# A change to a kernel

A Trainium2 kernel in raw Bass. Each change is traced through the code before it is run; then its result is given, and at the end why.

## The inputs

From the reference program:

~~~python
D_MODEL = 1024
BATCH = 1
SEQ = 256
DEPTH = 2
DEC_BATCH = 8
DEC_SEQ = 1
PAST_LEN = 1024
PAGE_SIZE = 128
N_EVEN = (DEPTH + 1) // 2
N_ODD = DEPTH // 2
MIX_WIDTH = D_MODEL
CONV_CH = MIX_WIDTH // 2
CONV_GROUPS = 8
CONV_W = 3
SGU_CH = MIX_WIDTH // 2
SGU_GROUPS = 4
SGU_GROUP_CH = SGU_CH // SGU_GROUPS
CHUNK = 128
N_HEADS = 16
HEAD_DIM = MIX_WIDTH // N_HEADS
N_KV_HEADS = 4
GROUP = N_HEADS // N_KV_HEADS
ROPE_DIM = HEAD_DIM // 4
ROPE_THETA = 500000.0
IDX_HEADS = 8
IDX_DIM = 64
IDX_ROPE_DIM = IDX_DIM // 4
TOPK_MAX = 256
Q_BLOCK = 64
D_FF = 256 * ((8 * D_MODEL // 3 + 255) // 256)
N_EXPERTS = 8
TOP_K = 2
D_EXPERT = D_MODEL
ALPHA = (2 * DEPTH) ** 0.25
BETA = (8 * DEPTH) ** -0.25
LN_EPS = 1e-5
EVEN_IN = 3 * CONV_CH + 2 * SGU_CH
EVEN_SPLITS = [CONV_CH, 2 * CONV_CH, 3 * CONV_CH, 3 * CONV_CH + SGU_CH]
Q_END = N_HEADS * HEAD_DIM
K_END = Q_END + N_KV_HEADS * HEAD_DIM
V_END = K_END + N_KV_HEADS * HEAD_DIM
QI_END = V_END + IDX_HEADS * IDX_DIM
~~~

The reference program's inputs, by name, type and shape:

~~~text
x_prompt: float32 [1, 256, 1024]
x_sample: float32 [8, 1, 1024]
cache_k: float32 [1, 80, 128, 4, 64]
cache_v: float32 [1, 80, 128, 4, 64]
cache_kidx: float32 [1, 80, 128, 64]
state_conv: float32 [1, 8, 2, 512]
page_table: int32 [8, 8]
ln1_g: float32 [2, 1024]
ln1_b: float32 [2, 1024]
ln2_g: float32 [2, 1024]
ln2_b: float32 [2, 1024]
w_in_even: float32 [1, 1024, 2560]
conv_w: float32 [1, 3, 512]
sgu_ln_g: float32 [1, 512]
sgu_ln_b: float32 [1, 512]
sgu_w: float32 [1, 4, 128, 128]
sgu_b: float32 [1, 4, 128]
w_out_even: float32 [1, 1024, 1024]
ffn_w1: float32 [1, 1024, 2816]
ffn_w3: float32 [1, 1024, 2816]
ffn_w2: float32 [1, 2816, 1024]
w_in_odd: float32 [1, 1024, 2120]
w_out_odd: float32 [1, 1024, 1024]
router_w: float32 [1, 1024, 8]
router_b: float32 [1, 8]
moe_w1: float32 [1, 8, 1024, 1024]
moe_w3: float32 [1, 8, 1024, 1024]
moe_w2: float32 [1, 8, 1024, 1024]
~~~

## The kernel

This version passes the check below. Parts that the changes do not touch are left out, as marked.

~~~python
from contextlib import ExitStack
import numpy as np
import concourse.bass as bass
from concourse import mybir
F32 = mybir.dt.float32
I32 = mybir.dt.int32
U32 = mybir.dt.uint32
ALU = mybir.AluOpType
ACT = mybir.ActivationFunctionType
AX = mybir.AxisListType.X
P = 128
D = 1024
KD = D // P
TP, TS = 256, 8
T = TP + TS
# ... lines 16 to 19 left out
CAP = 96
WIDE = 128
ROUNDS = -(-(TP + TS) // CAP)
MAXP = NE + 2 * (TP + TS) // CAP
# ... lines 24 to 34 left out
V_LN1G, V_LN1B, V_LN2G, V_LN2B, V_SG, V_SB, V_CW, NVEC = 0, 16, 32, 48, 64, 68, 72, 84
QI, KI, KK, VV, QQ = 0, 4, 5, 7, 9
ROPED = [QI, QI + 1, QI + 2, QI + 3, KI, KK, KK + 1] + [QQ + c for c in range(KD)]
class Count:
    def __init__(self, sem):
        self.sem, self.base, self.k, self.phase = sem, 0, 0, 0
    def inc(self, ins, by=1):
        ins.then_inc(self.sem, by)
        self.k += by
        return self.base + self.k
    def enter(self, i, per):
        self.start, self.per = self.base + self.k, per
        self.base, self.k, self.phase = self.start + i * per, 0, self.start
    def leave(self, n):
        assert self.k == self.per, (self.k, self.per)
        self.base, self.k = 0, self.start + n * self.per
        self.phase = 0
def build(nc, x_prompt, x_sample, cache_k, cache_v, cache_kidx, state_conv, page_table,
# ... lines 53 to 57 left out
    with ctx:
# ... lines 59 to 61 left out
        def sem(name):
            return ctx.enter_context(nc.semaphore(name))
# ... lines 64 to 78 left out
        vec = sb("vec", [P, NVEC])
# ... lines 80 to 119 left out
        iotac = sb("iotac", [P, CAP])
# ... lines 121 to 124 left out
        ident = square[:, 0, :]
        rot = square[:, 1, :]
        swap = square[:, 2, :]
        before = square[:, 3, :]
        all1 = square[:, 4, :]
        ps = [ctx.enter_context(nc.psum_tensor(f"ps{i}", [P, 512], F32)) for i in range(8)]
# ... lines 131 to 146 left out
        S = [scr[:, 2048 + 1024 * i:3072 + 1024 * i].rearrange("p (u h s) -> p u h s", u=2, h=2) for i in range(2)]
# ... lines 148 to 175 left out
        xrow = flat(hT)[:, 0:3072].rearrange("p (t d) -> p t d", t=3)
        xgT = flat(hT)[:, 3072:4096]
        hTs = flat(hT)[:, 4096:5120].rearrange("p (t h q) -> p t h q", t=4, h=2)
        hmid = flat(yT)[:, 1024:2048].rearrange("p (t n) -> p t n", t=4)
        xg = flat(rw)[:, 0:D]
        orow = flat(yT)[:, 0:1024].rearrange("p (t n) -> p t n", t=4)
        sel = scr[:, 0:3 * CAP].rearrange("p (t s) -> p t s", t=3)
# ... lines 183 to 198 left out
        silug = silu[:].rearrange("p a t -> p (a t)")[:, 0:512].rearrange("p (a n) -> p a n", a=2)
        sgb = flat(hT)[:, 0:512].rearrange("p (g i) -> p g i", g=4)
        def slab(s, k, n):
            return slot[s][:, 0:k * n].rearrange("p (k n) -> p k n", k=k)
        consts_in, even_in, idx_in = sem("consts_in"), sem("even_in"), sem("idx_in")
        ident_in, xs_in, x_in = sem("ident_in"), sem("xs_in"), [sem(f"x_in{t}") for t in range(2)]
        first_in = sem("first_in")
        xs_t, xs_copied = sem("xs_t"), sem("xs_copied")
        slab_in = [sem(f"slab_in{s}") for s in range(NSLOT)]
        pool_consts, causal_w = sem("pool_consts"), sem("causal_w")
        group_done = sem("group_done")
        group_free = sem("group_free")
        silu_done = sem("silu_done")
        even_t, even_tc = sem("even_t"), sem("even_tc")
        sq_done = sem("sq_done")
        strips_done, part_done, rg_done = sem("strips_done"), sem("part_done"), sem("rg_done")
        fold_done, hid_done, biased = sem("fold_done"), sem("hid_done"), sem("biased")
        strip_ready = sem("strip_ready")
        stats_done, var_done, std_done = sem("stats_done"), sem("var_done"), sem("std_done")
        centred, x_ready = sem("centred"), sem("x_ready")
        vt_done, vt_copied = sem("vt_done"), sem("vt_copied")
        z_done, z_t, z_copied = sem("z_done"), sem("z_t"), sem("z_copied")
        rot_done, roped, cosd = sem("rot_done"), sem("roped"), sem("cosd")
        tok_t, tok_copied = sem("tok_t"), sem("tok_copied")
        dots_done, rel_done, rel_used = sem("dots_done"), sem("rel_done"), sem("rel_used")
        sc_clear = sem("sc_clear")
        lg_done, lg_read, exp_done = sem("lg_done"), sem("lg_read"), sem("exp_done")
        on_done, ot_done, own_done, own_read = sem("on_done"), sem("ot_done"), sem("own_done"), sem("own_read")
        pt_done, pt_copied, o_done, o_copied = sem("pt_done"), sem("pt_copied"), sem("o_done"), sem("o_copied")
        idx_done, mask_in, kiw_in = sem("idx_done"), sem("mask_in"), sem("kiw_in")
        ki_in, ki_t, ki_copied = sem("ki_in"), sem("ki_t"), sem("ki_copied")
        wrow_done, prep_done, qi_ready, wm_done = sem("wrow_done"), sem("prep_done"), sem("qi_ready"), sem("wm_done")
        sdots_done, srel_done, sscore_done, x_copied = sem("sdots_done"), sem("srel_done"), sem("sscore_done"), sem("x_copied")
        ge_done, tally_done, key_read = sem("ge_done"), sem("tally_done"), sem("key_read")
        qw_done = sem("qw_done")
        k_in = [[sem(f"k_in{i}{j}") for j in range(4)] for i in range(2)]
        v_in = [sem(f"v_in{i}") for i in range(2)]
        k_t, k_copied, k_mm = sem("k_t"), sem("k_copied"), sem("k_mm")
        smax_done, sexp_done = sem("smax_done"), sem("sexp_done")
        spt_done, spt_copied, sv_done, om_done = sem("spt_done"), sem("spt_copied"), sem("sv_done"), sem("om_done")
        so_t, so_done = sem("so_t"), sem("so_done")
        route_in, route_done, gate_e = sem("route_in"), sem("route_done"), sem("gate_e")
        xt_t, xt_copied, rows_stored = sem("xt_t"), sem("xt_copied"), sem("rows_stored")
        passes_stored = sem("passes_stored")
        wr_ready, wr_t, wr_copied = sem("wr_ready"), sem("wr_t"), sem("wr_copied")
# ... lines 244 to 250 stand in the diff
        gated, h_done, h_t, h_copied, o_free = sem("gated"), sem("h_done"), sem("h_t"), sem("h_copied"), sem("o_free")
        res_in = [sem(f"res_in{t}") for t in range(3)]
        zeros_ready, rows_cleared = sem("zeros_ready"), sem("rows_cleared")
        fvar, fstd, final_ready = sem("fvar"), sem("fstd"), sem("final_ready")
        even_stored, state_stored, kv_stored, y_stored = (
            sem("even_stored"), sem("state_stored"), sem("kv_stored"), sem("y_stored"))
        dchain, tchain = sem("dchain"), sem("tchain")
        block = ctx.enter_context(nc.Block())
        S_EIN, S_EOUT, S_UP, S_UPLAST = (0, 1, 2, 3, 4), (5, 0), (1, 2, 3, 4, 5), 0
        S_DOWN, S_OIN, S_OOUT = (1, 2, 3, 4), (5, None, 1, 2, 3), (4, 5)
        EIN_ORDER = (4, 1, 2, 3, 0)
        TURN = (4, 5, 7)
        G_EIN = KD // 2
        MIX_ORDER = ((0, 0), (1, 0), (0, 1), (1, 1), (1, 2), (0, 2), (1, 3), (0, 3))
        G_MIX = G_EIN + 16
        G_EOUT = G_MIX + 8
        G_UP = G_EOUT + KD
        G_DOWN = G_UP + 2 * KF
        G_OIN = G_DOWN + KD
        G_OOUT = G_OIN + 18
        kdim = "(k p) n -> p k n"
        THIN = 64
        def tiles_at(i):
            return (0, 3, 5, 7, 11, 13)[i] if isinstance(i, int) else 3 * i - 2
        def rows_at(i):
            return CAP * i if isinstance(i, int) and i < 4 else CAP * i + WIDE - CAP
        def moe_slab(s):
            if s < 4:
                return slot[s][:, :].rearrange("p (k w n) -> p k w n", k=2, w=2)
            return slab(s, 4, D)
        def up_views(s):
            v = slot[s][:, :].rearrange("p (w k n) -> p w k n", w=2, k=KD)
            return v[:, 0], v[:, 1]
        @block.sync
        def _(sp):
            last = [None] * NSLOT
            def slot_free(s, value):
                if last[s] is not None:
                    sp.wait_ge(group_done, last[s])
                last[s] = value
            def load(s, dst, src):
                sp.dma_start(dst, src).then_inc(slab_in[s], 16)
            sp.dma_start(ident, c_square[0]).then_inc(ident_in, 16)
            for t in range(2):
                sp.dma_start(xtok[:, t, :], x_prompt[0, P * t:P * t + P, :]).then_inc(x_in[t], 16)
# ... lines 296 to 388 left out
            def next_expert(i):
                e = sp.value_load(qlist[0:1, i:i + 1] if isinstance(i, int) else qlist[0:1, bass.ds(i, 1)],
# ... lines 391 to 414 left out
        def _(pool):
            pool.memset(ones[:], 1.0 / D).then_inc(pool_consts, 1)
            pool.memset(one8[:], 1.0).then_inc(pool_consts, 1)
            pool.iota(iota24[:], pattern=[[0, 3], [1, 8]], base=0, channel_multiplier=0,
                      allow_small_or_imprecise_dtypes=True).then_inc(pool_consts, 1)
            pool.iota(iotac[:], pattern=[[1, CAP]], base=1, channel_multiplier=0,
# ... lines 421 to 439 left out
            pool.affine_select(out=wsr, in_=wsr, pattern=[[0, 4], [-1, P]], compare_op=ALU.is_ge, fill=0.0,
                               base=0, channel_multiplier=1).then_inc(causal_w, 1)
# ... lines 442 to 512 left out
            for t in range(3):
                m = P if t < 2 else 8
                pool.wait_ge(xhat_done, t + 1)
                for k in range(2):
                    pool.indirect_dma_start(out=r_rows, out_offset=bass.IndirectOffsetOnAxis(
                                                ap=rowk[0:m, t, k:k + 1].bitcast(U32), axis=0),
                                            in_=xrow[0:m, t, :], in_offset=None).then_inc(rows_stored, 16)
            pool.wait_ge(rows_stored, 96)
            pool.dma_start(xg[0:CAP], r_rows[CAP:2 * CAP, :]).then_inc(xg_in, 16)
            def rows_of(i, n):
                return r_rows[rows_at(i):rows_at(i) + n, :] if isinstance(i, int) else r_rows[bass.ds(rows_at(i), n), :]
            def one_pass(i, nt, fetch=CAP):
                pool.wait_ge(xq_t, 2 * i + 4)
# ... lines 526 to 549 left out
        def _(pe):
# ... lines 551 to 553 left out
            def arrived(s, by=16):
                loads[s].k += by
                pe.wait_ge(slab_in[s], loads[s].base + loads[s].k)
            def bank():
                g = done.base + done.k
# ... lines 559 to 612 left out
            def turn_rows(c):
# ... lines 614 to 616 left out
                for t in range(3):
                    m = P if t < 2 else 8
                    mm = pe.transpose(ps[TURN[c % 3]][0:m, P * t:P * t + P], rT[:, c, P * t:P * t + m], ident)
# ... lines 620 to 628 left out
            for q in range(4):
                b = bank()
                for t in range(2):
                    if q == 0:
                        pe.wait_ge(x_in[t], 16)
                    for c in range(2):
                        mm = pe.transpose(b[:, 256 * c + P * t:256 * c + P * t + P],
                                          xtok[:, t, 256 * q + P * c:256 * q + P * c + P], ident)
# ... lines 637 to 644 left out
            for n, s in enumerate(S_EIN[0:4]):
# ... lines 646 to 651 left out
                if n == 1:
# ... lines 653 to 660 left out
                    for g in range(4):
                        mm = pe.transpose(ps[7][:, P * g:P * g + P], wsr[:, g, :], ident)
# ... lines 663 to 665 left out
                if n == 3:
                    pe.wait_ge(x_ready, 4)
                    pe.wait_ge(even_tc, 2)
                    for t in range(2):
                        for c in range(4):
                            mm = pe.transpose(ps[6 + t][:, P * c:P * c + P], hT[:, 16 + c, P * t:P * t + P], ident)
# ... lines 672 to 684 left out
            def tails():
                pe.wait_ge(z_done, 1)
                for c in range(4):
                    mm = pe.transpose(ps[6][0:10, P * c:P * c + P], zlast[:, c, :], ident)
                mm.then_inc(z_t, 1)
                for c in range(4):
                    mm = pe.transpose(ps[7][0:8, P * c:P * c + P], hT[:, 16 + c, TP:T], ident)
# ... lines 692 to 704 left out
            def up(s, by=32, first=False):
                arrived(s, by)
                for j in range(2):
                    for a, v in enumerate(up_views(s)):
                        ready = (lambda k: (x_ready, 4 + k + 1)) if first and j == 0 and a == 0 else None
# ... lines 710 to 714 left out
            for n, sl in enumerate(S_UP[1:] + S_UP + (S_UPLAST,)):
                up(sl, first=(n == 0))
# ... lines 717 to 720 left out
            for i in range(2):
                for pair in range(2):
# ... lines 723 to 725 left out
                    for j in range(2):
                        c = 4 * i + 2 * pair + j
                        first = (lambda k: (group_free, G_UP + 2 * k + 2)) if c == 0 else None
                        group(lambda k: slab(pr[k // 11], 11, 256)[:, k % 11, P * j:P * j + P],
                              lambda k: hT[:, k, :], KF, ready=first)
# ... lines 731 to 738 left out
                        for a in range(4):
                            mm = pe.transpose(ps[6 + c % 2][:, P * a:P * a + P], kiraw[:, c, P * a:P * a + P], ident)
# ... lines 741 to 760 left out
            def dots(u):
                t, c0 = u // 2, 2 * (u % 2)
                L = P * (t + 1)
# ... lines 764 to 820 left out
            for i in range(KD):
# ... lines 822 to 834 left out
                if i == 6:
# ... lines 836 to 838 left out
                    for t in range(2):
                        for c in range(4):
                            mm = pe.transpose(ps[5 + t][:, P * c:P * c + P], hT[:, KK + c, P * t:P * t + P], ident)
                    mm.then_inc(tok_t, 1)
                if i == 7:
                    pe.wait_ge(tok_copied, 2)
                    for c in range(4):
                        pe.transpose(ps[5][0:8, P * c:P * c + P], hT[:, KK + c, TP:T], ident)
# ... lines 847 to 852 left out
            def k_unit(n, jj, j):
# ... lines 854 to 858 left out
                for r in range(4):
                    mm = pe.transpose(ps[i % 2][:, P * r:P * r + P],
                                      kraw[n % 2][j][:, 256 * r + P * jj:256 * r + P * jj + P], ident)
# ... lines 862 to 870 left out
            def logits(u):
                t, c0 = u // 4, 2 * (u % 4)
                L = P * (t + 1)
# ... lines 874 to 887 left out
            def probs_t(u, half):
# ... lines 889 to 894 left out
                for c in range(2):
                    for k in range(nb):
                        mm = pe.transpose(ps[6][:, P * (c * nb + k):P * (c * nb + k) + P],
                                          S[u % 2][:, half, c, P * k:P * k + P], ident)
# ... lines 899 to 917 left out
            def heads_t(u):
                pe.wait_ge(on_done, u + 1)
                for c in range(2):
                    mm = pe.transpose(ps[7][:, 256 + P * c:256 + P * c + P], on[u % 2][:, P * c:P * c + P], ident)
# ... lines 922 to 977 left out
            for u in range(4, 8):
# ... lines 979 to 983 left out
                if u == 5:
                    pe.wait_ge(sexp_done, 1)
                    for a in range(2):
                        for r in range(4):
                            mm = pe.transpose(ps[2 + a][:, P * r:P * r + P],
                                              SS[:, 512 * a + P * r:512 * a + P * r + P], ident)
                    mm.then_inc(spt_done, 1)
                if u == 6:
                    pe.wait_ge(spt_copied, 2)
                    pe.transpose(ps[2][0:8, 0:P], SS[:, 1024:1032], ident).then_inc(spt_done, 1)
                if u == 7:
                    sample_values(1)
                values(u, 0)
                values(u, 1)
                if u == 6:
                    pe.wait_ge(spt_copied, 3)
                    sample_values(0)
            for par in range(2):
                pe.wait_ge(om_done, par + 1)
            for j in range(2):
                for par in range(2):
                    mm = pe.matmul(ps[0][:, 32 * j:32 * j + 32], om[par][:, P * j:P * j + P], pickq,
                                   start=(par == 0), stop=(par == 1))
            mm.then_inc(so_t, 1)
            heads_t(7)
            pe.wait_ge(so_done, 1)
            pe.wait_ge(o_copied, 8)
            for n, sl in enumerate(S_OOUT):
                arrived(sl, 64)
                for j in range(4):
                    c = 4 * n + j
                    group(lambda k: slab(sl, KD, 512)[:, k, P * j:P * j + P], y, KD)
                    if c:
                        turn_rows(c - 1)
                    if c == 5:
                        router(0)
            turn_rows(KD - 1)
            router(1).then_inc(l_done, 1)
            pe.wait_ge(l_copied, 1)
            for t in range(3):
                m = P if t < 2 else 8
                mm = pe.matmul(ps[6][0:m, 288 + 8 * t:296 + 8 * t], lsb[:, P * t:P * t + m], comb[:], start=True, stop=True)
            mm.then_inc(route_done, 1)
            def keep_busy(n):
                for _ in range(n):
                    pe.matmul(ps[2][:, 0:2 * P], ident, square[:, 1:3, :].rearrange("p a q -> p (a q)"), start=True, stop=True)
            keep_busy(9)
            pe.wait_ge(chosen, 1)
            for t in range(4):
                m = 8 if t == 2 else P
                out = ps[6][0:m, 320 + 8 * t:328 + 8 * t]
                last = min(t, 2)
                for k in range(last + 1):
                    mk = P if k < 2 else 8
                    w = before if k == t else all1
                    mm = pe.matmul(out, w[0:mk, 0:m], choice[0:mk, 2, k, :], start=(k == 0), stop=(k == last))
            mm.then_inc(counted, 1)
# ... lines 1041 to 1054 stand in the diff
                for a in range(2):
                    for c in range(4):
                        mm = pe.transpose(ps[a][:, cap * c:cap * c + cap], xg[0:cap, P * (4 * a + c):P * (4 * a + c) + P],
                                          square[0:cap, 0, 0:cap])
                    mm.then_inc(xq_t, 1)
            def one_pass(i, nt, after):
                base, cap = tiles_at(i), max(32 * nt, CAP)
                turned = (3, 7, 3) if nt < 4 else (2, 3, 2, 3)
                def hidden_t(t):
                    pe.wait_ge(h_done, base + (t + 1 if nt < 4 else max(t + 1, 3 + t % 2)))
                    if t >= 2:
                        pe.wait_ge(h_copied, base + t - 1)
                    for half in range(2):
                        mm = pe.transpose(ps[turned[t]][:, P * half:P * half + P], hmid[:, t, P * half:P * half + P], ident)
                    mm.then_inc(h_t, 1)
                def down(t, m):
                    if m % 4 == 0:
                        pe.wait_ge(h_copied, base + t + 1)
                    for j in range(4):
                        mm = pe.matmul(ps[4 + t][32 * j:32 * j + 32, 0:256],
# ... lines 1075 to 1082 stand in the diff
                        for j in range(4):
                            mm = pe.matmul(ps[t][32 * j:32 * j + 32, :].rearrange("p (w n) -> p w n", w=2),
                                           xgT[:, cap * k + 32 * t:cap * k + 32 * t + 32],
                                           moe_slab(k // 2)[:, k % 2, :, 256 * j:256 * j + 256],
                                           start=(k == 0), stop=(k == KD - 1))
                        if k == KD - 1:
                            mm.then_inc(w13_done, 1)
                    if k in (1, 3, 5):
                        mm.then_inc(k_used, 1)
                if not isinstance(i, int) or i:
                    pe.wait_ge(o_free, tiles_at(i))
                hidden_t(0)
                hidden_t(1)
                pe.wait_ge(xg_in, 16 * (i + 1))
                rows_t(after)
                arrived(4)
                for t in range(nt):
                    for m in range(4):
                        mm = down(t, m)
                    if t + 2 < nt:
                        hidden_t(t + 2)
                mm.then_inc(m_used, 1)
                arrived(5)
                for t in range(nt):
                    for m in range(4, KD):
                        mm = down(t, m)
                    mm.then_inc(w2_done, 1)
            one_pass(0, 3, CAP)
            one_pass(1, 2, CAP)
            one_pass(2, 2, WIDE)
            one_pass(3, 4, CAP)
            one_pass(4, 2, CAP)
            with pe.Fori(5, n) as i:
                for s in range(NSLOT):
                    loads[s].enter(i - 5, 32 if s < 4 else 16)
                one_pass(i, 3, CAP)
                for s in range(NSLOT):
                    loads[s].leave(n - 5)
        @block.scalar
        def _(act):
            act.dma_start(xstok, x_sample[:, 0, :]).then_inc(xs_in, 16)
            act.wait_ge(first_in, 16)
            act.dma_start(square[:, 1:5, :], c_square[1:5].rearrange("a p q -> p a q")).then_inc(consts_in, 16)
            norms, cen = [0], [0]
            def squares(n, src, ready):
                for c in range(n):
                    act.wait_ge(ready[0], ready[1] + c + 1)
                    act.activation(sqT[:, c, :], src[:, c, :], ACT.Square).then_inc(sq_done, 1)
            def ki_copy(b):
                act.wait_ge(ki_t, b + 1)
                act.copy(kiT[:, b], ps[6 + b % 2][:, :]).then_inc(ki_copied, 1)
            def open_norm(raw, scaled, g0, g, b, beside=None):
                act.mul(scaled[:, :, T], vec[:, g:g + KD], -1.0)
                act.copy(scaled[:, :, T + 1], vec[:, b:b + KD])
                for c in range(KD):
                    act.wait_ge(group_free, g0 + c + 1)
                    act.activation(sqT[:, c, :], raw[:, c, :], ACT.Square).then_inc(sq_done, 1)
                    act.activation(scaled[:, c, 0:T], raw[:, c, :], ACT.Identity,
                                   scale=vec[:, g + c:g + c + 1]).then_inc(rg_done, 1)
                    if beside:
                        beside(c)
            def norm(n, dst, src, g, b, between=None):
# ... lines 1145 to 1147 left out
                for c in range(n):
                    cen[0] += 1
                    act.wait_ge(centred, cen[0])
                    act.activation(dst[:, c, :], src[:, c, :], ACT.Identity, scale=vec[:, g + c:g + c + 1],
                                   bias=vec[:, b + c:b + c + 1]).then_inc(x_ready, 1)
# ... lines 1153 to 1176 left out
            open_norm(rT, xw, G_EOUT, V_LN1G, V_LN1B)
            norm(KD, rT, rT, V_LN1G, V_LN1B, between=lambda c: silus(c // 4) if c in (3, 7) else None)
# ... lines 1179 to 1188 left out
            def evac(i, dst):
                act.wait_ge(group_done, G_OIN + i + 1)
                act.copy(dst, ps[(G_OIN + i) % NB][:, 0:T]).then_inc(group_free, 1)
            def relus(u):
                L = P * (u // 2 + 1)
# ... lines 1194 to 1213 left out
            for i in range(KD):
# ... lines 1215 to 1224 left out
                if i == 3:
                    act.wait_ge(sscore_done, 1)
                    for e in range(2):
                        act.copy(X[:, 0:1024].rearrange("q (c e p) -> q e c p", c=4, e=2)[:, e],
                                 ps[5 + e][:, :].rearrange("q (c p) -> q c p", c=4)).then_inc(x_copied, 1)
                    act.copy(X[:, 1024:1032], ps[7][:, 272:280]).then_inc(x_copied, 1)
                if i == 6:
                    act.wait_ge(tok_t, 1)
                    for t in range(2):
                        act.copy(ktv[:, t, :], ps[5 + t][:, :]).then_inc(tok_copied, 1)
                if i == 7:
                    act.wait_ge(tok_t, 2)
                    act.copy(kvs[:], ps[5][0:8, :]).then_inc(tok_copied, 1)
                    act.copy(kit[:, 0:2, :], ps[6][:, 0:128].rearrange("p (t d) -> p t d", t=2)).then_inc(tok_copied, 1)
                    act.copy(kit[0:8, 2, :], ps[6][0:8, 128:192]).then_inc(tok_copied, 1)
            def k_copy(n, jj, j):
# ... lines 1241 to 1244 left out
                act.copy(KT[n % 2][:, j, jj, :], ps[i % 2][:, :]).then_inc(k_copied, 1)
            def exps(u, half):
                L = P * (u // 4 + 1)
                act.wait_ge(lg_read, 2 * u + half + 1)
                for c in range(2):
                    col = 4 * (u % 4) + 2 * c + half
                    row_ = S[u % 2][:, half, c, 0:L]
                    ins = act.activation(row_, row_, ACT.Exp, bias=stat[:, col:col + 1],
                                         accum_out=stat[:, 16 + col:17 + col])
                ins.then_inc(exp_done, 1)
            def probs_by_key(u, half):
# ... lines 1256 to 1260 left out
                act.copy(PT[v % 2][:, 0:n], ps[6][:, 0:n]).then_inc(pt_copied, 1)
            def heads_out(u):
                t, c0 = u // 4, 2 * (u % 4)
                act.wait_ge(ot_done, u + 1)
                act.copy(yT[:, c0:c0 + 2, P * t:P * t + P],
# ... lines 1266 to 1276 left out
                    heads_out(u - 1)
                k_copy(u, 0, 2)
                k_copy(u, 0, 3)
                probs_by_key(u, 0)
                k_copy(u, 1, 0)
                exps(u + 1, 0)
                probs_by_key(u, 1)
                k_copy(u, 1, 1)
                exps(u + 1, 1)
                k_copy(u, 1, 2)
                k_copy(u, 1, 3)
            exps(5, 0)
            exps(5, 1)
            for u in range(4, 8):
                probs_by_key(u, 0)
                heads_out(u - 1)
                probs_by_key(u, 1)
                if u < 6:
                    exps(u + 2, 0)
                    exps(u + 2, 1)
                if u == 4:
                    act.wait_ge(smax_done, 1)
                    act.activation(SS, SS, ACT.Exp, bias=sst[:, 2:3], accum_out=sst[:, 3:4]).then_inc(sexp_done, 1)
                if u == 5:
                    act.wait_ge(spt_done, 1)
                    for a in range(2):
                        act.copy(PTs[:, 4 * a:4 * a + 4, :].rearrange("p r q -> p (r q)"),
                                 ps[2 + a][:, :]).then_inc(spt_copied, 1)
                if u == 6:
                    act.wait_ge(spt_done, 2)
                    act.copy(PTs[0:8, 8, :], ps[2][0:8, 0:P]).then_inc(spt_copied, 1)
            heads_out(7)
            act.activation(tstd, eps[:, 0:1].to_broadcast([P, 3]), ACT.Sqrt)
            for c in range(KD):
                if c == KD - 1:
                    act.wait_ge(l_done, 1)
                    act.copy(lsb, ps[6][:, 0:T]).then_inc(l_copied, 1)
                act.wait_ge(xt_t, c + 1)
                act.copy(xrow[:, 0:2, P * c:P * c + P],
                         ps[TURN[c % 3]][:, 0:2 * P].rearrange("p (t d) -> p t d", t=2))
                act.copy(xrow[0:8, 2, P * c:P * c + P], ps[TURN[c % 3]][0:8, 2 * P:3 * P]).then_inc(xt_copied, 1)
            act.wait_ge(tvar_done, 3)
            act.activation(tstd, mv[:, :, 1], ACT.Sqrt, bias=eps[:, 0:1]).then_inc(tstd_done, 1)
            act.wait_ge(tscale_done, 1)
            act.wait_ge(xt_copied, KD)
            for t in range(3):
# ... lines 1323 to 1328 stand in the diff
            act.wait_ge(rows_cleared, 16)
            n = act.value_load(npass[0:1, 0:1], min_val=NE, max_val=MAXP)
            def one_pass(i, nt):
                base = tiles_at(i)
                turned = (3, 7, 3) if nt < 4 else (2, 3, 2, 3)
                for t in range(nt):
                    act.wait_ge(w13_done, base + t + 1)
                    if t >= 2:
                        act.wait_ge(h_done, base + t - 1)
                    act.activation(silug[:, t % 2, :], ps[t][:, 0:256], ACT.Silu).then_inc(gated, 1)
                for t in range(nt):
                    act.wait_ge(h_t, base + t + 1)
                    act.copy(hTs[:, t].rearrange("p h q -> p (h q)"), ps[turned[t]][:, 0:256]).then_inc(h_copied, 1)
            one_pass(0, 3)
            one_pass(1, 2)
            one_pass(2, 2)
            one_pass(3, 4)
            one_pass(4, 2)
            with act.Fori(5, n) as i:
                one_pass(i, 3)
            for t in range(3):
                m = P if t < 2 else 8
                act.wait_ge(fvar, t + 1)
                act.activation(fin[0:m, t, 14:15], fin[0:m, t, 13:14], ACT.Sqrt, bias=eps[0:m, 0:1]).then_inc(fstd, 1)
        @block.vector
        def _(dve):
            V = nc.vector
            chain = Count(dchain)
            free = Count(group_free)
            norms = [0]
            def mark(ins):
                return chain.inc(ins)
            def link(ins):
                dve.wait_ge(dchain, chain.inc(ins))
            def filled(ahead=0):
                dve.wait_ge(group_done, free.base + free.k + 1 + ahead)
                return ps[(free.phase + free.k + ahead) % NB]
            def residual(n, out, x):
                for c in range(n):
                    free.inc(V.scalar_tensor_tensor(out=out[:, c, :], in0=x[:, c, :], scalar=ALPHA,
                                                    in1=filled()[:, 0:T], op0=ALU.mult, op1=ALU.add))
            folds, parts = [0], [0]
            def fold_a(i, dst):
                b = filled()
                link(V.tensor_copy(fc[:, 2 * i:2 * i + 2], b[:, T:T + 2]))
                free.inc(V.scalar_tensor_tensor(out=dst, in0=mean[:], scalar=fc[:, 2 * i:2 * i + 1],
# ... lines 1375 to 1382 left out
            def open_norm(src, first, step):
# ... lines 1384 to 1391 left out
                fold_a(0, first)
# ... lines 1393 to 1396 left out
                fold_b(first)
# ... lines 1398 to 1403 left out
            def norm(n, src):
# ... lines 1405 to 1413 left out
                at = [mark(V.tensor_tensor(src[:, 0, :], src[:, 0, :], mean[:], ALU.subtract))]
# ... lines 1415 to 1421 left out
            for row in range(4):
                ins = V.memset(strip[32 * row:32 * row + 1, row % 2:row % 2 + 1], 1.0)
            ins.then_inc(strip_ready, 1)
# ... lines 1425 to 1440 left out
            V.tensor_copy(vec[:], ps[6][:, 0:NVEC])
# ... lines 1442 to 1451 left out
            per_k = lambda v: vec[:, v:v + KD].unsqueeze(2).to_broadcast([P, KD, NE])
            mark(V.tensor_tensor(wrx[:, :, 0:NE], wrt[:], per_k(V_LN1G + 8), ALU.mult))
            link(V.tensor_tensor(wrt[:], wrt[:], per_k(V_LN1B + 8), ALU.mult))
# ... lines 1455 to 1459 left out
            w_ = lambda j, c: vec[:, V_CW + 4 * j + c:V_CW + 4 * j + c + 1]
# ... lines 1461 to 1479 left out
            for t in range(2):
                ins = V.tensor_copy(vtok[:, t, :], ps[6 + t][:, :])
            ins.then_inc(vt_copied, 1)
# ... lines 1483 to 1524 left out
            for m in range(2, 20):
                silus.k += 1
                dve.wait_ge(silu_done, silus.base + silus.k)
                hidden(m, hT[:, m, :])
            for m in range(2):
                silus.k += 1
                dve.wait_ge(silu_done, silus.base + silus.k)
# ... lines 1532 to 1569 left out
            def weigh(u):
                t, c0 = u // 2, 2 * (u % 2)
                L = P * (t + 1)
                if u == 0:
                    dve.wait_ge(sc_clear, 2)
                for half in range(2):
                    v = 2 * u + half
                    dve.wait_ge(rel_done, v + 1)
                    for c in range(2):
                        wgt = wit[:, t, 2 * (c0 + c) + half:2 * (c0 + c) + half + 1]
                        ins = V.scalar_tensor_tensor(out=sc[:, t, 0:L], in0=rel[half][:, c, 0:L], scalar=wgt,
                                                     in1=sc[:, t, 0:L], op0=ALU.mult, op1=ALU.add)
                        if c == 0:
                            link(ins)
                    ins.then_inc(rel_used, 1)
                    dve.wait_ge(rel_used, v + 1)
            def select(t, rounds):
                L = P * (t + 1)
# ... lines 1588 to 1637 left out
            for j in range(2):
                q = hT[:, QQ + 4 * j:QQ + 4 * j + 4, TP:T].rearrange("p x b -> p b x")
                for half, rows in ((0, lo), (1, hi)):
                    at = slice(16 + 8 * j + 4 * half, 20 + 8 * j + 4 * half)
                    ins = V.tensor_copy(qw[rows, j, :, at], q[rows])
            ins.then_inc(qw_done, 1)
            def masked_logits(u):
                t = u // 4
                L = P * (t + 1)
# ... lines 1647 to 1728 left out
            for j in range(2):
                ins = V.tensor_copy(yT[:, 4 * j:4 * j + 4, TP:T],
                                    ps[0][:, 32 * j:32 * j + 32].rearrange("p (b g) -> p g b", b=8))
            ins.then_inc(so_done, 1)
            def part(c):
                dve.wait_ge(xt_copied, c + 1)
                for t in range(3):
                    m = P if t < 2 else 8
                    ins = V.bn_stats(bnp[0:m, t, 6 * c:6 * c + 6], xrow[0:m, t, P * c:P * c + P])
                ins.then_inc(part_read, 1)
# ... lines 1739 to 1778 left out
            V.tensor_tensor(choice[:, 2], choice[:, 0], choice[:, 1], ALU.add).then_inc(chosen, 1)
            dve.wait_ge(counted, 1)
            mark(V.scalar_tensor_tensor(out=place[:, 0:2, :], in0=ps[6][:, 320:336].rearrange("p (t e) -> p t e", t=2),
                                        scalar=1.0, in1=choice[:, 2, 0:2, :], op0=ALU.add, op1=ALU.mult))
            link(V.scalar_tensor_tensor(out=place[0:8, 2, :], in0=ps[6][0:8, 336:344],
                                        scalar=1.0, in1=choice[0:8, 2, 2, :], op0=ALU.add, op1=ALU.mult))
            V.tensor_tensor(sel, iotac[:].unsqueeze(1).to_broadcast([P, 3, CAP]),
                            place[:, :, 0:1].to_broadcast([P, 3, CAP]), ALU.is_equal).then_inc(sel_ready, 1)
            by_tile = lambda a: a.unsqueeze(1).to_broadcast([P, 3, NE])
            counts = ps[6][:, 344:352]
            link(V.scalar_tensor_tensor(out=keyed, in0=iota8, scalar=-1.0 / 16, in1=counts, op0=ALU.mult, op1=ALU.add))
            link(V.memset(keyed[:, 0:1], -1.0))
            link(V.tensor_tensor(larger, keyed.unsqueeze(1).to_broadcast([P, NE, NE]),
                                 keyed.unsqueeze(2).to_broadcast([P, NE, NE]), ALU.is_gt))
            link(V.tensor_reduce(out=rank, in_=larger, axis=AX, op=ALU.add))
            mark(V.tensor_scalar(wide32, rank, 0.0, float(WIDE - CAP), ALU.is_equal, ALU.mult))
            mark(V.tensor_scalar(basew, rank, float(CAP), float(4 * CAP + WIDE - CAP - 1), ALU.mult, ALU.add))
            link(V.tensor_scalar(thin32, rank, 4.0, float(CAP - THIN), ALU.is_ge, ALU.mult))
            link(V.memset(thin32[:, 0:1], 0.0))
            mark(V.tensor_scalar(sixth, rank, 6.0, float(WIDE), ALU.is_ge, ALU.mult))
            link(V.scalar_tensor_tensor(out=basew, in0=wide32, scalar=-1.0 - CAP / (WIDE - CAP), in1=basew,
                                        op0=ALU.mult, op1=ALU.add))
            link(V.tensor_tensor(basew, basew, sixth, ALU.add))
            mark(V.scalar_tensor_tensor(out=basew, in0=thin32, scalar=-1.0 - 7 * CAP / (CAP - THIN), in1=basew,
                                        op0=ALU.mult, op1=ALU.add))
            link(V.tensor_tensor(slack, wide32, thin32, ALU.subtract))
            mark(V.tensor_tensor(beyond, place[:], by_tile(slack), ALU.subtract))
            link(V.tensor_tensor(keyed, counts, slack, ALU.subtract))
            mark(V.tensor_scalar(over_f[:, 0:8], keyed, float(CAP), None, ALU.is_gt))
            link(V.tensor_scalar(over_f[:, 8:16], keyed, 2.0 * CAP, None, ALU.is_gt))
            link(V.tensor_tensor_scan(over_p, over_f, over_f, 0.0, ALU.add, ALU.bypass))
            V.tensor_scalar(npass[:], over_p[0:1, 15:16], float(NE), None, ALU.add).then_inc(passes_ready, 1)
            link(V.memset(basew[:, 0:1], -1.0))
            mark(V.tensor_tensor(tmp8[:], place[:], by_tile(basew), ALU.add))
            link(V.tensor_tensor(far2, slack, basew, ALU.add))
            link(V.scalar_tensor_tensor(out=far1, in0=over_p[:, 0:8], scalar=float(CAP), in1=far2,
                                        op0=ALU.mult, op1=ALU.subtract))
            link(V.tensor_tensor(far2, over_p[:, 8:16], over_p[:, 0:8], ALU.subtract))
            mark(V.tensor_scalar(far1, far1, 7.0 * CAP + (WIDE - CAP) - CAP - 1.0, None, ALU.add))
            link(V.tensor_scalar(far2, far2, float(CAP), float(-CAP), ALU.mult, ALU.add))
            for far, first in ((far1, CAP + 1.0), (far2, 2.0 * CAP + 1.0)):
                link(V.scalar_tensor_tensor(out=tmp8b[:], in0=beyond, scalar=first, in1=by_tile(far),
                                            op0=ALU.is_ge, op1=ALU.mult))
                link(V.tensor_tensor(tmp8[:], tmp8[:], tmp8b[:], ALU.add))
            for k in range(2):
                link(V.tensor_tensor(tmp8b[:], tmp8[:], choice[:, k], ALU.mult))
# ... lines 1825 to 1830 stand in the diff
                                        op0=ALU.mult, op1=ALU.add))
            link(V.scalar_tensor_tensor(out=late[0:1], in0=thin32[0:1], scalar=-7.0 / (CAP - THIN), in1=late[0:1],
                                        op0=ALU.mult, op1=ALU.add))
            mark(V.tensor_scalar(at_pass[:, 0:8], late[0:1], 5.0, None, ALU.add))
            link(V.scalar_tensor_tensor(out=at_pass[:, 8:24], in0=over_p[0:1], scalar=8.0, in1=over_f[0:1],
                                        op0=ALU.add, op1=ALU.mult))
            link(V.memset(at_pass[:, 0:1], 0.0))
            link(V.tensor_tensor(match, at_pass.unsqueeze(1).to_broadcast([1, 16, 24]),
                                 iotac[0:1, 0:16].unsqueeze(2).to_broadcast([1, 16, 24]), ALU.is_equal))
# ... lines 1840 to 1854 stand in the diff
            mark(V.tensor_tensor(gate[:, 3, :], gate[:, 2, :], gate[:, 1, :], ALU.mult))
            dve.wait_ge(rows_stored, 96)
            dve.wait_ge(gb_in, 64)
            for a, (op0, op1) in enumerate(((ALU.mult, ALU.mult), (ALU.mult, ALU.add))):
                for t in range(3):
                    m = P if t < 2 else 8
                    mine, wide_ = xrow[0:m, t, :], gbc[a][0:m]
                    mark(V.scalar_tensor_tensor(out=mine, in0=(mine, wide_)[a], scalar=ALPHA, in1=(wide_, mine)[a],
                                                op0=op0, op1=op1))
                dve.wait_ge(dchain, chain.k)
            def one_pass(i, nt, after):
                base = tiles_at(i)
                for t in range(nt):
                    dve.wait_ge(gated, base + t + 1)
                    V.tensor_tensor(hmid[:, t, :], silug[:, t % 2, :], ps[t][:, 256:512], ALU.mult).then_inc(h_done, 1)
                rows_by_channel((0, 1), 2 * i + 2, after)
                dve.wait_ge(rows_stored, 96 + 64 * i)
                for t in range(nt):
                    dve.wait_ge(w2_done, base + t + 1)
                    V.tensor_copy(orow[:, t, :], ps[4 + t][:, 0:256]).then_inc(o_free, 1)
            one_pass(0, 3, CAP)
            one_pass(1, 2, CAP)
            one_pass(2, 2, WIDE)
            one_pass(3, 4, CAP)
            one_pass(4, 2, CAP)
            dve.wait_ge(passes_ready, 1)
            n = dve.value_load(npass[0:1, 0:1], min_val=NE, max_val=MAXP)
            with dve.Fori(5, n) as i:
                one_pass(i, 3, CAP)
            tail = Count(tchain)
            then = lambda ins: dve.wait_ge(tchain, tail.inc(ins))
            def centre(t):
                m = P if t < 2 else 8
                a, b = res[0:m, t, 0, :], res[0:m, t, 1, :]
                dve.wait_ge(res_in[t], 32)
                then(V.scalar_tensor_tensor(out=a, in0=a, scalar=gate[0:m, 2, t:t + 1], in1=xrow[0:m, t, :],
                                            op0=ALU.mult, op1=ALU.add))
                then(V.scalar_tensor_tensor(out=a, in0=b, scalar=gate[0:m, 3, t:t + 1], in1=a,
                                            op0=ALU.mult, op1=ALU.add))
                for h in range(2):
                    ins = V.bn_stats(fin[0:m, t, 6 * h:6 * h + 6], a[:, 512 * h:512 * h + 512])
                then(ins)
                V.bn_aggr(fin[0:m, t, 12:14], fin[0:m, t, 0:12]).then_inc(fvar, 1)
                dve.wait_ge(fvar, t + 1)
                then(V.scalar_tensor_tensor(out=a, in0=a, scalar=fin[0:m, t, 12:13], in1=cache[0:m, 0:D],
# ... lines 1900 to 1910 left out
def constants():
# ... lines 1912 to 1935 left out
    for half in range(2):
# ... lines 1937 to 1944 left out
    first = (row % 16).astype(np.uint32) << np.uint32(28)
    first = np.where(row % 16 >= 8, first ^ np.uint32(0x80000000), first ^ np.uint32(0xFFFFFFFF)).astype(np.uint32)
    tail[:, 137] = np.where(row % 16 == 0, np.float32(-3e38), first.view(np.float32))
# ... lines 1948 to 1963 left out
def kernel(**inputs):
# ... lines 1965 to 1971 left out
    scratch = [nc.dram_tensor(name, shape, F32, kind="Internal").ap()
               for name, shape in (("r_rows", ((MAXP + 3) * CAP, D)),)]
# ... lines 1974 to 1978 left out
~~~

## The check

Each version is built for the chip and then run in the instruction-level simulator with its race detector on. The run must end, and the outputs must be finite and agree with the reference within bounds. A version can fail by a data race, a semaphore race, a deadlock, NaN or inf, wrong values, a read of memory that it has not written, or a refusal by the build. The simulator fills memory that was never written with NaN and refuses most reads of bytes that still belong to an earlier tile.

## Change 1, to the kernel above

~~~diff
--- before.py
+++ after.py
@@ -244,7 +244,7 @@
         part_read, tvar_done, tstd_done, tscale_done = sem("part_read"), sem("tvar_done"), sem("tstd_done"), sem("tscale_done")
         l_done, l_copied, xhat_done = sem("l_done"), sem("l_copied"), sem("xhat_done")
         chosen, counted, passes_ready = sem("chosen"), sem("counted"), sem("passes_ready")
-        sel_ready, sel_done, cur_ready = sem("sel_ready"), sem("sel_done"), sem("cur_ready")
+        sel_ready, sel_done, sel_copied = sem("sel_ready"), sem("sel_done"), sem("sel_copied")
         xg_in, rowk_ready, gb_in = sem("xg_in"), sem("rowk_ready"), sem("gb_in")
         list_ready, xq_t, xq_copied = sem("list_ready"), sem("xq_t"), sem("xq_copied")
         k_used, m_used, w13_done, w2_done = sem("k_used"), sem("m_used"), sem("w13_done"), sem("w2_done")
@@ -1041,14 +1041,20 @@
             keep_busy(2)
             pe.wait_ge(sel_ready, 1)
             pe.wait_ge(xhat_done, 3)
-            for a in range(2):
-                for c in range(4):
-                    for t in range(3):
-                        m = P if t < 2 else 8
-                        mm = pe.matmul(ps[(3, 7)[a]][:, CAP * c:CAP * c + CAP],
-                                       xrow[0:m, t, P * (4 * a + c):P * (4 * a + c) + P], sel[0:m, t, :],
+            for u in range(3):
+                for t in range(3):
+                    m = P if t < 2 else 8
+                    for j in range(4):
+                        mm = pe.matmul(ps[(3, 3, 7)[u]][32 * j:32 * j + 32, 256 * (u % 2):256 * (u % 2) + 256],
+                                       sel[0:m, t, 32 * u:32 * u + 32], xrow[0:m, t, 256 * j:256 * j + 256],
                                        start=(t == 0), stop=(t == 2))
-                mm.then_inc(xq_t, 1)
+                if u:
+                    mm.then_inc(sel_done, 1)
+            for u in range(3):
+                pe.wait_ge(sel_copied, (1, 1, 2)[u])
+                for half in range(2):
+                    mm = pe.transpose(ps[half][:, P * u:P * u + P], hmid[:, u, P * half:P * half + P], ident)
+            mm.then_inc(xq_t, 2)
             pe.wait_ge(passes_ready, 1)
             n = pe.value_load(npass[0:1, 0:1], min_val=NE, max_val=MAXP)
             def rows_t(cap):
@@ -1075,8 +1081,10 @@
                                        hTs[:, t, m % 2, 32 * (m // 2):32 * (m // 2) + 32],
                                        moe_slab(4 + m // 4)[:, m % 4, 256 * j:256 * j + 256], start=(m == 0), stop=(m == KD - 1))
                     return mm
-                pe.wait_ge(xq_copied, 2 * i + 2)
+                pe.wait_ge(xq_copied, 2 * i + 1)
                 for k in range(KD):
+                    if k == KD // 2:
+                        pe.wait_ge(xq_copied, 2 * i + 2)
                     if k % 2 == 0:
                         arrived(k // 2, 32)
                     for t in range(nt):
@@ -1323,6 +1331,10 @@
                 m = P if t < 2 else 8
                 act.activation(xrow[0:m, t, :], xrow[0:m, t, :], ACT.Identity, scale=tscale[0:m, t:t + 1],
                                bias=nbias[0:m, t:t + 1]).then_inc(xhat_done, 1)
+            for a in range(2):
+                act.wait_ge(sel_done, a + 1)
+                act.copy(hmid[:, 2 * a:(2, 3)[a], :].rearrange("p u n -> p (u n)"),
+                         ps[(3, 7)[a]][:, 0:(512, 256)[a]]).then_inc(sel_copied, 1)
             act.wait_ge(route_in, 1)
             act.activation(gate[:, 1, :], gate[:, 0, :], ACT.Exp).then_inc(gate_e, 1)
             act.wait_ge(passes_ready, 1)
@@ -1825,6 +1837,22 @@
                 link(V.tensor_reduce(out=rowf[:, k, :], in_=tmp8b[:], axis=AX, op=ALU.add))
                 ins = V.tensor_copy(rowk[:, :, k], rowf[:, k, :])
             ins.then_inc(rowk_ready, 1)
+            def rows_by_channel(banks, base, cap):
+                for a in range(2):
+                    dve.wait_ge(xq_t, base + a + 1)
+                    for c in range(4 * a, 4 * a + 4):
+                        ins = V.tensor_scalar(xgT[:, cap * c:cap * c + cap], ps[banks[a]][:, cap * (c % 4):cap * (c % 4) + cap],
+                                              vec[:, V_LN1G + 8 + c:V_LN1G + 9 + c], vec[:, V_LN1B + 8 + c:V_LN1B + 9 + c],
+                                              ALU.mult, ALU.add)
+                    ins.then_inc(xq_copied, 1)
+            dve.wait_ge(xq_t, 2)
+            for c in range(KD):
+                ins = V.tensor_scalar(xgT[:, CAP * c:CAP * c + CAP].rearrange("p (u s) -> p u s", u=3),
+                                      ps[c % 2][:, 0:3 * P].rearrange("p (u j s) -> p j u s", u=3, j=4)[:, c // 2],
+                                      vec[:, V_LN1G + 8 + c:V_LN1G + 9 + c], vec[:, V_LN1B + 8 + c:V_LN1B + 9 + c],
+                                      ALU.mult, ALU.add)
+                if c % 4 == 3:
+                    ins.then_inc(xq_copied, 1)
             link(V.scalar_tensor_tensor(out=late[0:1], in0=wide32[0:1], scalar=-1.0 / (WIDE - CAP), in1=rank[0:1],
                                         op0=ALU.mult, op1=ALU.add))
             link(V.scalar_tensor_tensor(out=late[0:1], in0=sixth[0:1], scalar=1.0 / WIDE, in1=late[0:1],
@@ -1840,15 +1868,6 @@
             link(V.tensor_tensor(match, match, iota24[0:1, :].unsqueeze(1).to_broadcast([1, 16, 24]), ALU.mult))
             link(V.tensor_reduce(out=listed, in_=match, axis=AX, op=ALU.add))
             V.tensor_copy(qlist[:], listed).then_inc(list_ready, 1)
-            def rows_by_channel(banks, base, cap):
-                for a in range(2):
-                    dve.wait_ge(xq_t, base + a + 1)
-                    for c in range(4 * a, 4 * a + 4):
-                        ins = V.tensor_scalar(xgT[:, cap * c:cap * c + cap], ps[banks[a]][:, cap * (c % 4):cap * (c % 4) + cap],
-                                              vec[:, V_LN1G + 8 + c:V_LN1G + 9 + c], vec[:, V_LN1B + 8 + c:V_LN1B + 9 + c],
-                                              ALU.mult, ALU.add)
-                    ins.then_inc(xq_copied, 1)
-            rows_by_channel((3, 7), 0, CAP)
             dve.wait_ge(gate_e, 1)
             link(V.tensor_scalar(gate[:, 2, :], gate[:, 1, :], 1.0, None, ALU.add))
             link(V.reciprocal(gate[:, 2, :], gate[:, 2, :]))
~~~

### Trace

1. Hunks, in order.
- Semaphores: `cur_ready` gives way to `sel_copied`.
- PE selection: the old form wrote channel-major rows into ps[3] and ps[7]. The new form computes `sel` (stationary) by `xrow` (moving) into ps[3] and ps[7], incs `sel_done`, then transposes `hmid` into ps[0] and ps[1] and incs `xq_t` by 2.
- PE `one_pass`: the wait at the top drops from `xq_copied` 2i+2 to 2i+1, and the 2i+2 wait moves to k == 4.
- ACT: two copies from ps[3] and ps[7] to `hmid`, inc `sel_copied`.
- DVE: `rows_by_channel` is defined earlier, and its first call is replaced by eight inline `tensor_scalar` from ps[0] and ps[1] to `xgT`, with incs of `xq_copied` at c = 3 and c = 7.
- DVE: the old definition and call are removed.

2. `cur_ready`. No printed line uses it apart from its creation. The left-out lines cannot be checked. `sel_copied` is created and then used by ACT (inc) and PE (wait).

3. Selection matmuls. For u = 0, t = 0, j = 0 the output is ps[3][0:32, 0:256], with stationary `sel[0:128, 0, 0:32]` and moving `xrow[0:128, 0, 0:256]`. For u = 1 it is ps[3][32j.., 256:512], since 256*(1%2) = 256. For u = 2 it is ps[7][32j.., 0:256]. At t = 2, m = 8 on both operands. Each output is 256 fp32 inside one bank, starting at partition 0, 32, 64 or 96. Do the starts damage another open group? The four j groups lie in four different quadrants. The u = 1 start clears bits over bank 3 only after u = 0 has finished its t = 2. By the Trainium skill's PSUM page a start clears bits and not data, so columns 0:256 survive. This closes.

4. ACT copies. `sel_done` reaches 1 at u = 1 and 2 at u = 2. Copy a = 0 moves ps[3][:, 0:512] to `hmid[:, 0:2]`, 512 values on each side. Copy a = 1 moves ps[7][:, 0:256] to `hmid[:, 2:3]`, 256 values. Is `hmid` free? It is `flat(yT)[:, 1024:2048]`. The last printed reader is the output projection `group(..., y, KD)`, which PE issues before the selection matmuls. Matmuls complete in program order, so `sel_done` covers it. Other aliases of yT may sit in lines left out and cannot be settled.

5. Transposes. `pe.wait_ge(sel_copied, (1, 1, 2)[u])` covers hmid 0, 1 and 2. The result is ps[half][p, 128u + 32j + s] = row 32u+s, channel 256j + 128*half + p, so channel tile c = 2j + half. The DVE view `"p (u j s) -> p j u s"` indexed by c // 2 on ps[c % 2] reads the same location. For c = 5 it takes ps[1], j = 2, channels 640 to 767, which is correct. The output `xgT[:, 96c:96c+96]` splits into 3 × 32. The values are right. Banks 0 and 1 were last used by the projection groups. Lines 614 to 616, which would show the wait before each turn, are left out. `xhat_done` 3 follows all of `xt_copied`, and those transposes read the residual that DVE produced from those banks.

6. `mm.then_inc(xq_t, 2)`. The Trainium skill's overview says that compute semaphores increment by 1. Is a step of 2 refused? The skill names no refusal, so a small build risk stays open. As a count it works: the DVE wait is 2, later `rows_t` incs give 3 and 4, and Pool waits 2i+4. The last transpose completes after all the others, so a single inc covers both banks.

7. Removed first call. The in-place `xrow` update on DVE needs the selection matmuls to be finished. `dve.wait_ge(xq_t, 2)` now stands earlier in the same queue and supplies that. `rows_by_channel` is defined before its use in `one_pass`.

8. The relaxed wait in pass 0. What does PE write after `xq_copied` ≥ 1? The loop for k = 0 with nt = 3 writes `ps[t][32 * j:32 * j + 32, :]` for t = 0, 1, 2. These are banks 0, 1 and 2, whole width, `start=(k == 0)`. DVE incs `xq_copied` to 1 on c = 3. It still has to run:
- c = 4: reads ps[0][:, 0:384] at j = 2
- c = 5: reads ps[1] at j = 2
- c = 6: reads ps[0] at j = 3
- c = 7: reads ps[1] at j = 3, inc to 2

The new transposes put all eight channel tiles across both banks, so the first inc frees neither bank. PE's next wait for DVE, `pe.wait_ge(xq_copied, 2 * i + 2)`, stands at k == 4, after 4 × 3 × 4 = 48 matmuls into those banks.

9. Does something else order them? Between the 2i+1 wait and the k = 0 matmul stands only `arrived(k // 2, 32)`, a slab DMA wait. `o_free` is waited on after the k loop. `passes_ready` is incremented by DVE before the conversions. Whether the SP loads of expert 0 depend on `list_ready` (after c = 7 on DVE) lies in lines 296 to 414, left out. The selection fixes expert 0 for pass 0 through `place[:, :, 0:1]`, so its slabs need no list. The suspicion stands for pass 0: PE writes ps[0] while DVE reads c = 4 and c = 6.

10. A later pass, to see whether the finding depends on those unseen lines. In pass 0 PE runs `rows_t(after)`, which transposes into ps[0] (a = 0) and ps[1] (a = 1). DVE's `rows_by_channel((0, 1), 2, after)` reads ps[0] and incs `xq_copied` to 3, then reads ps[1] and incs it to 4. Pass 1 on PE starts after 3. Its k = 0, t = 1 matmul writes ps[1], whose a = 1 reads are covered only by 4, at k == 4. Of the printed PE waits before that, `h_copied` for the down matmuls comes from ACT after `h_t`, and `h_done` in `hidden_t` comes from DVE ahead of its `rows_by_channel`; neither depends on the DVE reads. If loading pass 1 waits on `list_ready`, that inc precedes the pass 0 `rows_by_channel` in the DVE queue and does not cover it either. Passes 2, 3, 4 and the loop repeat this pattern.

11. Would the `xgT` side be sound? Passes read columns of k = 0 to 3 after 2i+1 and k = 4 to 7 after 2i+2, and the tiles are written in that order. That half closes. The fault is only in the PSUM banks.

12. Weighing. The first fault met is in pass 0: PE overwrites ps[0] and ps[1] while DVE still has to read c = 4 to 7 from them. This is a write against a read in the same bank and quadrants, and no printed wait orders it. The same gap on ps[1] recurs in each later pass. Wrong values could follow from overwritten rows, but the race detector should report the unordered accesses first. The step-of-2 increment is a lesser doubt. The forecast is a data race.

Verdict before the run: it fails with a data race (chance of passing: 4 in 100).

### Result

The version failed with a data race.

~~~text
PsumBankConflict: PSUM bank conflict (core 0): PE WRITE(ps0) and the earlier DVE READ(ps0) both use PSUM bank 0, partitions 0-31, and nothing orders them: the earlier instruction is DVE instruction #518 and engine PE is only synchronized with DVE instructions through #515.
Prior Instruction I-5874 : DVE TensorScalarPtr out=[dt.float32@hT_set+3648:[[5808, 128], [1, 96]]] in=[dt.float32@ps0_set+96:[[512, 128], [128, 3], [1, 32]], dt.float32@vec_set+14:[[84, 128], [1, 1]], dt.float32@vec_set+30:[[84, 128], [1, 1]]] op0=AluOpType.mult reverse0=False op1=AluOpType.add reverse1=False apply_transpose=False is_tensor_scalar_addr=False is_scalar_tensor_tensor=False is_tensor_tensor_scan=False negate_second_output=False 
Current Instruction I-3023 :  PE Matmult wait:S[slab_in0]>=96 out=[dt.float32@ps0_set:[[512, 32], [1, 512]]] in=[dt.float32@slot0_set:[[4096, 128], [1024, 2], [1, 256]], dt.float32@hT_set+3072:[[5808, 128], [1, 32]]] start_tensor_calc=True stop_tensor_calc=False tile_size=(128, 32) tile_position=(0, 0) 
~~~

## Trying a fix

Step 8 found it: the read is c = 6 (`ps0_set+96`, output offset 3648 = 3072 + 6 × 96), DVE #518; PE had waited only through #515, c = 3. Step 10's gap comes from the same relaxed wait, so restoring 2i+2 before k = 0 mends both.

~~~diff
--- before.py
+++ after.py
@@ -1082,8 +1082,6 @@
                                        moe_slab(4 + m // 4)[:, m % 4, 256 * j:256 * j + 256], start=(m == 0), stop=(m == KD - 1))
                     return mm
-                pe.wait_ge(xq_copied, 2 * i + 1)
+                pe.wait_ge(xq_copied, 2 * i + 2)
                 for k in range(KD):
-                    if k == KD // 2:
-                        pe.wait_ge(xq_copied, 2 * i + 2)
                     if k % 2 == 0:
                         arrived(k // 2, 32)
~~~

The second `xq_copied` increment follows c = 7 in pass 0 and the last `ps[1]` read in later passes, so every read of banks 0 and 1 precedes the k = 0 matmuls. No count changes and no wait cycle appears: DVE reaches that increment needing only `xq_t`, which PE has already given. What remains is a fault hidden behind the first, perhaps in left-out aliases of `yT`; the selection layout traced correct, so a pass is likely. Chance of passing: 91 in 100.

The patched version passed the check.

The run confirms that the wait for `2 * i + 2` closes the conflict in the simulator; the patched version was not run on a chip. The patch cures it, giving up the start of k = 0 to 3 on the first count. For pass 0 alone, transposing into banks the k loop does not write would be another cure. "needing only `xq_t`" is false: before later increments DVE also waits on `gate_e`, `gb_in`, `rows_stored`, `gated` and `w2_done`.

## Why change 1 failed

By the Trainium skill's PSUM page, accesses of different engines to one bank and quadrant must be ordered. Before the change the full wait for `2 * i + 2` stood ahead of the k loop, and pass 0's rows lay in ps[3] and ps[7], outside that loop's banks. A chip is exposed too: the page gives PSUM_COLLISION and wrong data when the accesses overlap, and the matmul can also overwrite unread values.

The trace in hindsight. Step 8 decided it: the first increment frees neither bank. Its 4 × 3 × 4 = 48 matmuls are spread over banks 0, 1 and 2; 32 of them go into banks 0 and 1, which the conversions read. Step 4 leaves other yT aliases open, and step 9 leaves open the SP loads; the message settles the latter for pass 0, because the matmul's slab wait left PE synchronized with DVE only through the first increment. Step 6's doubt about `mm.then_inc(xq_t, 2)` is settled for the build and simulator: the failing version ran, and the patched version keeps the line and passes. Step 10's later gap on ps[1] was not reached by the failing run; the patched version does not have it, as it waits for `2 * i + 2` in each pass.

To carry over. When a wait on PSUM evacuation is split into two counts, list which banks and quadrants the reads after the first count still touch and compare them with those that the waiting engine accesses before the second count; readiness of the SBUF operand does not free the source bank.
